# A change to a kernel

A Trainium2 kernel in raw Bass. Each change is traced through the code before it is run; then its result is given, and at the end why.

## The inputs

From the reference program:

~~~python
D_MODEL = 1024
BATCH = 1
SEQ = 512
DEPTH = 2
CTX_LEN = 256
GRID_W = 64
HEAD_DIM = 64
D_MIX = D_MODEL
GROUP_W = D_MIX // 4
Q_BLOCK = 128
ROPE_THETA = 10000.0
NORM_EPS = 1e-6
D_FF = 2816
MLA_HEADS = 4
MLA_Q_RANK = 256
MLA_KV_RANK = 128
MLA_NOPE = 64
MLA_ROPE = 32
MLA_V = 64
RWKV_HEADS = 4
RWKV_N = 64
RWKV_W_LORA = 32
RWKV_A_LORA = 32
RWKV_G_LORA = 64
RWKV_LNX_EPS = 64e-5
NA_HEADS = 4
NA_WIN_R = 8
NA_WIN_C = 16
GQA_Q_HEADS = 4
GQA_KV_HEADS = 2
MLA_COLS = MLA_Q_RANK + MLA_KV_RANK + MLA_ROPE
RWKV_COLS = 3 * GROUP_W + 2 * RWKV_W_LORA + 2 * RWKV_A_LORA + RWKV_G_LORA
NA_COLS = 3 * GROUP_W
GQA_COLS = (GQA_Q_HEADS + 2 * GQA_KV_HEADS) * HEAD_DIM
N_IN_COLS = MLA_COLS + RWKV_COLS + NA_COLS + GQA_COLS
MIX_SPLITS = [MLA_COLS, MLA_COLS + RWKV_COLS, MLA_COLS + RWKV_COLS + NA_COLS]
kernel_name = 'hybrid_parallel_group_diffusion_trunk'
~~~

The reference program's inputs, by name, type and shape:

~~~text
x: float32 [1, 512, 1024]
c: float32 [1, 1024]
ctx: float32 [1, 256, 1024]
c_ctx: float32 [1024]
w_mod: float32 [2, 1024, 9216]
b_mod: float32 [2, 9216]
norm_ffn1: float32 [2, 1024]
ffn1_w_gu: float32 [2, 1024, 5632]
ffn1_w_down: float32 [2, 2816, 1024]
norm_mix: float32 [2, 1024]
w_in: float32 [2, 1024, 2656]
w_out: float32 [2, 1024, 1024]
mla_q_norm: float32 [2, 256]
mla_kv_norm: float32 [2, 128]
mla_w_uq: float32 [2, 256, 384]
mla_w_ukv: float32 [2, 128, 512]
mla_qn: float32 [2, 96]
mla_kn: float32 [2, 96]
rwkv_shift: float32 [2, 2, 960]
rwkv_w0: float32 [2, 2, 256]
rwkv_w2: float32 [2, 2, 32, 256]
rwkv_a0: float32 [2, 2, 256]
rwkv_a2: float32 [2, 2, 32, 256]
rwkv_g2: float32 [2, 64, 256]
rwkv_k_k: float32 [2, 256]
rwkv_k_a: float32 [2, 256]
rwkv_r_k: float32 [2, 4, 64]
rwkv_lnx_g: float32 [2, 256]
rwkv_lnx_b: float32 [2, 256]
na_qn: float32 [2, 64]
na_kn: float32 [2, 64]
na_rpb: float32 [2, 4, 15, 31]
gqa_qn: float32 [2, 64]
gqa_kn: float32 [2, 64]
norm_ffn2: float32 [2, 1024]
ffn2_w_gu: float32 [2, 1024, 5632]
ffn2_w_down: float32 [2, 2816, 1024]
~~~

## The kernel

This version passes the check below. Parts that the changes do not touch are left out, as marked.

~~~python
from contextlib import ExitStack
import numpy as np
import concourse.bass as bass
from concourse import mybir
F32 = mybir.dt.float32
F32R = mybir.dt.float32r
ACT = mybir.ActivationFunctionType
ALU = mybir.AluOpType
AXX = mybir.AxisListType.X
P = 128
D_MODEL, SEQ, CTX, DEPTH, D_FF = 1024, 512, 256, 2, 2816
GRID_W, HEAD = 64, 64
# ... lines 13 to 15 left out
NTP = 784
LAT, CTXT = slice(0, SEQ), slice(SEQ, NT)
NF = D_FF // P
NFH = NF // 2
NTT = NT // P
# ... lines 21 to 24 left out
CH = 64
NCH = NT // CH
# ... lines 27 to 38 left out
CONSTS = ["ident", "ones", "ones64", "rot_g", "rot_m", "sel_kr", "ident2"]
class Signal:
    def __init__(self, sem, first=0):
        self.sem, self.base = sem, first
    def at(self, n):
        return self.base + n
    def phase_end(self, n):
        self.base += n
def build_trunk(nc, A):
    with ExitStack() as ctx:
        start = (nc.sbuf_base + 63) // 64 * 64
        R_H = start
        R_N = R_H + KD * NT * 4
        R_G = R_N + 2 * KD * NTP * 4
        R_W = R_G + 2 * NFH * NT * 4
        R_T = R_W + 6 * NFH * P * 4
        arena_size = nc.sbuf_usable_end - start
        ctx.enter_context(nc.sbuf_tensor("arena", [P, (arena_size - 64) // 4], F32))
        place = {"T": R_T}
        def at(name, shape, off, dt=F32):
            return nc.alloc_sbuf_tensor_at(name, shape, dt, offset=off)
        def tmp(name, shape, dt=F32):
            n = 4 * int(np.prod(shape[1:]))
            t = at(name, shape, place["T"], dt)
            place["T"] += (n + 31) // 32 * 32
            assert place["T"] <= start + arena_size, (name, place["T"])
            return t
        TOK = NT * 4
# ... lines 67 to 80 left out
        K_ = {n: const[:, i, :] for i, n in enumerate(CONSTS)}
# ... lines 82 to 102 left out
        ps = ctx.enter_context(nc.psum_tensor("ps", [P, 8, 512], F32))
        psf = ps[:, :, :].rearrange("p a b -> p (a b)")
# ... lines 105 to 114 left out
        def sem(name, first=0):
# ... lines 116 to 156 left out
        def split_hi(act, s, kt, use):
            act.wait_ge(raw_loaded[s].sem, 16 * use + raw_loaded[s].at(16))
            act.wait_ge(block_done[s].sem, block_done[s].at(use))
            act.activation(w_hi[s][:, 0:kt, :].rearrange("p k n -> p (k n)"), raw[s][:, 0:kt * P],
                           ACT.Copy).then_inc(hi_ready[s].sem, 1)
        def split_lo(dve, s, kt, use):
            dve.wait_ge(hi_ready[s].sem, hi_ready[s].at(use + 1))
            dve.tensor_tensor(w_lo[s][:, 0:kt, :].rearrange("p k n -> p (k n)"), raw[s][:, 0:kt * P],
                              w_hi[s][:, 0:kt, :].rearrange("p k n -> p (k n)").bitcast(F32),
                              ALU.subtract).then_inc(lo_ready[s].sem, 1)
# ... lines 167 to 171 left out
        def product(pe, s, kt, out, mov_hi, mov_lo, nt, tile_ready=None, spans=None, before=0):
            spans = spans or ([(0, 512, 0), (512, NT, 512)] if nt == NT else [(0, 512, 0)])
            for k in range(kt):
                if tile_ready is not None:
                    pe.wait_ge(tile_ready.sem, tile_ready.at(before + k + 1))
# ... lines 177 to 197 left out
        def copy_cond(act, banks):
            for w, bank in enumerate(banks):
                act.wait_ge(cond_spread.sem, cond_spread.at(w + 1))
                act.activation(cond_rows[:, w, :], psf[:, bank * 512:bank * 512 + D_MODEL],
                               ACT.Copy).then_inc(cond_copied.sem, 1)
# ... lines 203 to 208 left out
        def mod_slot(dve, l, buf, j, before, last_buf, last_uses):
            dve.wait_ge(mod_loaded[buf].sem, before * 16 + mod_loaded[buf].at(16))
# ... lines 211 to 231 left out
        def mod_finish(dve, l, bank, j0, j1, n):
            a = COLS["bmod"][0]
            for w in range(2):
                dve.tensor_tensor(mod[l][:, w, j0:j1],
                                  ps[:, bank, 2 * j0:2 * j1].rearrange("p (j w) -> p w j", w=2)[:, w, :],
                                  cols[l][:, a + j0:a + j1], ALU.add).then_inc(mod_ready.sem, 1)
# ... lines 238 to 242 left out
        def setup():
            n_setup = [0]
            with nc.Block() as block:
# ... lines 246 to 256 left out
                def _(pool):
# ... lines 258 to 261 left out
                    for k in range(1, KD - 1):
# ... lines 263 to 265 left out
                        pool.tensor_tensor(sum_sq[:, 0:NT], sum_sq[:, 0:NT], h_sq[:, :], ALU.add).then_inc(sq_summed.sem, 1)
# ... lines 267 to 277 left out
                def _(dve):
                    dve.memset(ps[:, 0:MOD_FIRST // FIRST_GROUP, :], 0.0).then_inc(mod_zeroed.sem, 1)
                    dve.wait_ge(cond_step.sem, 1)
                    dve.scalar_tensor_tensor(out=cond[:, 1, :], in0=cond[:, 0, :], scalar=1.0, in1=c_raw[:, :],
                                             op0=ALU.add, op1=ALU.mult).then_inc(cond_ready.sem, 1)
                    dve.wait_ge(cond_ready.sem, 1)
                    dve.tensor_scalar(cond[:, 2, :], cond[:, 1, :], 0.5, None, ALU.mult).then_inc(cond_ready.sem, 1)
                    for g in range(MOD_FIRST // FIRST_GROUP):
                        dve.wait_ge(mod_first_ready.sem, g + 1)
                        dve.tensor_copy(mod_row_first[:, g * 512:(g + 1) * 512], ps[:, g, :]).then_inc(mod_copied.sem, 1)
# ... lines 288 to 327 left out
        def shifts_hi(act, l, part, nt, o=0):
            act.wait_ge(moda_ready.sem, moda_ready.at(2 * o + 2))
            act.activation(hn_hi[:, :, nt:nt + 2], shifts_of(l, part), ACT.Copy).then_inc(hn_hi_ready.sem, 1)
        def shifts_lo(dve, l, part, nt, o=0):
# ... lines 332 to 335 left out
            dve.tensor_tensor(hn_lo[:, :, nt:nt + 2], shifts_of(l, part), hn_hi[:, :, nt:nt + 2].bitcast(F32),
                              ALU.subtract).then_inc(hn_lo_ready.sem, 1)
# ... lines 338 to 365 left out
        def sums_dve(dve, nt, half):
# ... lines 367 to 369 left out
            dve.tensor_tensor(sum_sq[:, 0:nt], sum_sq[:, 0:nt], h_sq[:, 0:nt], ALU.add).then_inc(sum_ready.sem, 1)
# ... lines 371 to 373 left out
        def square_residual(pool, s, tile, n, summed, first=False):
# ... lines 375 to 382 left out
            pool.tensor_tensor(sum_sq[:, 0:NT], sum_sq[:, 0:NT], h_sq[:, :], ALU.add).then_inc(sq_summed.sem, 1)
# ... lines 384 to 407 left out
        def ffn(l, which, nt, following, mod_plan=None, more=True, fresh=False, nxt=None):
# ... lines 409 to 414 left out
            with nc.Block() as block:
# ... lines 416 to 444 left out
                def _(act):
# ... lines 446 to 454 left out
                    def gate_up(i, half, last):
# ... lines 456 to 467 left out
                        act.activation(g_hi[:, bass.ds(i, 1), 0:nt].rearrange("p a t -> p (a t)"), glu[:, 0:nt],
                                       ACT.Copy).then_inc(g_hi_ready.sem, 1)
# ... lines 470 to 489 left out
                def _(dve):
# ... lines 491 to 500 left out
                    def gate_up(i, half, last):
# ... lines 502 to 508 left out
                        dve.scalar_tensor_tensor(out=tanh_g[:, 0:nt], in0=tanh_g[:, 0:nt], scalar=1.0, in1=gate[:, 0:nt],
                                                 op0=ALU.add, op1=ALU.mult).then_inc(silu_ready.sem, 1)
# ... lines 511 to 524 left out
                        dve.tensor_tensor(g_lo[:, bass.ds(i, 1), 0:nt].rearrange("p a t -> p (a t)"), glu[:, 0:nt],
                                          g_hi[:, bass.ds(i, 1), 0:nt].rearrange("p a t -> p (a t)").bitcast(F32),
                                          ALU.subtract).then_inc(g_lo_ready.sem, 1)
# ... lines 528 to 555 left out
                def _(pe):
# ... lines 557 to 570 left out
                    for half in range(2):
# ... lines 572 to 575 left out
                        def down(i, first):
                            for s in range(2):
# ... lines 578 to 581 left out
                                product(pe, s, NFH, ps_slot[s], g_hi, g_lo, nt, g_lo_ready if first and s == 0 else None,
                                        before=half * NFH)
# ... lines 584 to 689 left out
        def out_proj(l, nt, following, nxt, spread):
            pairs = KD // 2
            COND_BANKS = (4, 6)
            with nc.Block() as block:
# ... lines 694 to 703 left out
                def _(act):
                    split_hi(act, 0, KD, 0)
                    for k in range(KD):
                        act.activation(g_hi[:, k, 0:nt], mix[:, k, 0:nt], ACT.Copy).then_inc(mix_hi_ready.sem, 1)
# ... lines 708 to 720 left out
                def _(dve):
                    split_lo(dve, 0, KD, 0)
                    for k in range(KD):
                        dve.wait_ge(mix_hi_ready.sem, mix_hi_ready.at(k + 1))
                        dve.tensor_tensor(g_lo[:, k, 0:nt], mix[:, k, 0:nt], g_hi[:, k, 0:nt].bitcast(F32),
                                          ALU.subtract).then_inc(mix_lo_ready.sem, 1)
# ... lines 727 to 801 left out
        def qkv(l):
# ... lines 803 to 811 left out
            with nc.Block() as block:
# ... lines 813 to 819 left out
                def _(act):
# ... lines 821 to 840 left out
                    for gi, g in enumerate(groups):
# ... lines 842 to 846 left out
                        if gi == 0:
                            for m in range(N_PROJ):
                                act.wait_ge(proj_ready.sem, proj_ready.at(m + 1))
                                ps_proj = ps_projs[m % 2]
                                if m < 8:
                                    dst = (q_mla[m] if m < 4 else k_mla[m - 4])[0:MLA_D, :]
                                    act.activation(dst, ps_proj[0:MLA_D, :], ACT.Copy).then_inc(proj_copied.sem, 1)
                                else:
                                    act.activation(v_mla[:, 3 * (m - 8):3 * (m - 7), :].rearrange("p a b -> p (a b)"),
                                                   ps_proj, ACT.Copy).then_inc(proj_copied.sem, 1)
                            act.wait_ge(proj_copied.sem, proj_copied.at(N_PROJ))
                @block.tensor
                def _(pe):
# ... lines 860 to 866 left out
                    def sums(n):
                        tiles, rows, ones = units[n][0:3]
                        M = rows.stop
# ... lines 870 to 890 left out
                    def projections():
# ... lines 892 to 894 left out
                        for m in range(N_PROJ):
# ... lines 896 to 913 left out
                            else:
                                for j in range(3):
                                    tt = 3 * (m - 8) + j
# ... lines 917 to 940 left out
                def _(dve):
# ... lines 942 to 952 left out
                    def apply_rope(n):
# ... lines 954 to 966 left out
                        dve.tensor_tensor(tiles[0][:, LAT], rot_c[rows, r % 2, :], rot_s[rows, :],
                                          ALU.add).then_inc(roped.sem, 1)
# ... lines 969 to 987 left out
        def attention(l, nt):
# ... lines 989 to 1016 left out
            with nc.Block() as block:
# ... lines 1018 to 1065 left out
                def _(act):
                    for n in range(N + 3):
# ... lines 1068 to 1075 left out
                        if 1 <= n <= N:
# ... lines 1077 to 1081 left out
                            act.activation(probs_t[:, m % 2, k0:NT], ps_t[:, k0:NT], ACT.Copy).then_inc(probs_t_ready.sem, 1)
                        if group_end(n - 3):
# ... lines 1084 to 1086 left out
                            act.activation(mix[:, t:t + 2, qt * P:(qt + 1) * P],
                                           ps[:, 6 + m % 2, P:3 * P].rearrange("p (a b) -> p a b", b=P),
                                           ACT.Copy).then_inc(mix_ready.sem, 1)
# ... lines 1090 to 1110 left out
                def _(dve):
                    a, b = COLS["mu0"]
                    a1, b1 = COLS["mu1"]
                    dve.tensor_tensor(keep[:, :], cols[l][:, a:b], cols[l][:, a1:b1], ALU.add).then_inc(keep_ready.sem, 1)
                    dve.wait_ge(keep_ready.sem, keep_ready.at(1))
                    dve.tensor_scalar(keep[:, :], keep[:, :], -1.0, 1.0, ALU.mult, ALU.add).then_inc(keep_ready.sem, 1)
                    for n in range(N + 3):
                        if n < N:
# ... lines 1119 to 1121 left out
                            if has_bias(n):
                                b0 = (7 - 2 * qt - 1) * GRID_W
                                dve.tensor_tensor(ps_s[n % 2][:, LAT], ps_s[n % 2][:, LAT], bias[:, hd, b0:b0 + SEQ],
                                                  ALU.add).then_inc(biased.sem, 1)
# ... lines 1126 to 1130 left out
                        if 2 <= n <= N + 1:
# ... lines 1132 to 1140 left out
                            dve.tensor_scalar(o_nat[:, g % 2, hd * HEAD:(hd + 1) * HEAD], ps[:, 6 + m % 2, 0:HEAD],
                                              stats[:, 8 + m % 4:9 + m % 4], None, ALU.mult).then_inc(o_ready.sem, 1)
            for x, n in ((scores_ready, N), (biased, biases[N]), (max_ready, N), (exp_ready, N), (probs_turned, N),
                         (probs_t_ready, N), (pv_ready, N), (sum_inverted, N), (o_ready, N), (o_turned, N // 4),
                         (mix_ready, N // 4), (keep_ready, 2), (shift_step, 4 * SHIFTED)):
# ... lines 1146 to 1152 stand in the diff
        k_nat = tmp("k_nat", [P, NTT, P])
        state = tmp("state", [P, 2, CH])
        chunk_decay = tmp("chunk_decay", [P, 2, NCH])
# ... lines 1156 to 1163 stand in the diff
        a_mv = at("a_mv", [P, UNITS, P], R_G + 19 * TOK)
        b_nat = at("b_nat", [P, NTT, P], R_G + 21 * TOK)
        r_eff = at("r_eff", [P, NT], R_G)
# ... lines 1167 to 1174 stand in the diff
        f.append(tmp("f6", [P, NT]))
        y_sum = [at(f"y_sum{i}", [P, NT], R_N + (2 + i) * TOK) for i in range(2)]
        kd_sum = [at(f"kd_sum{i}", [P, NT], R_N + (KD + 2 + i) * TOK) for i in range(2)]
# ... lines 1178 to 1186 left out
        wkv_scores, wkv_masked = sem("wkv_scores"), sem("wkv_masked")
        lx_ready, lx_masked, step_ready, x_ready = sem("lx_ready"), sem("lx_masked"), sem("inv_step"), sem("x_ready")
        mv_ready, mv_copied, w_ready, w_copied = sem("mv_ready"), sem("mv_copied"), sem("w_ready"), sem("w_copied")
        chunk_ready, reff_ready, yloc_copied, trans_ready, sadd_copied = (
# ... lines 1191 to 1194 left out
        def rwkv(l, nt, following):
# ... lines 1196 to 1198 left out
            slots = [psf[:, i * 1024:i * 1024 + NT] for i in range(4)]
            GROUPS, LEVELS = 3, 6
            UG = UNITS // GROUPS
            CTX_CH = list(range(SEQ // CH, NCH))
            LAT_CH = list(range(SEQ // CH))
# ... lines 1204 to 1210 stand in the diff
                if r >= 1:
                    dve.wait_ge(features.sem, features.at(r))
                    dve.wait_ge(exps_out.sem, exps_out.at(5 * r))
                link(dve.tensor_scalar(f[2][:, :], f[0][:, :], 0.5, 0.5, ALU.mult, ALU.add))
                dve.tensor_tensor_scan(f[3][:, :], scan_ones[:, :], f[2][:, :], 0.0, ALU.mult,
                                       ALU.add).then_inc(gates_ready.sem, 1)
                dve.wait_ge(gate_tanh.sem, gate_tanh.at(2 * r + 2))
                link(dve.tensor_scalar(f[0][:, :], f[1][:, :], 0.5, 0.5, ALU.mult, ALU.add))
                dve.tensor_scalar(f[1][:, :], f[0][:, :], col("ka", hp), ka_rest[:, hp:hp + 1], ALU.mult,
                                  ALU.add).then_inc(gates_ready.sem, 1)
            def feature_products(eng, link, r, before_keys=None):
# ... lines 1222 to 1250 left out
            with nc.Block() as block:
                @block.sync
                def _(sp):
                    sp.dma_start(lora[:, :], A["lora"][l]).then_inc(lora_loaded.sem, 16)
                    sp.dma_start(scan_ones[:, :], A["scan"]).then_inc(scan_loaded.sem, 16)
                    sp.dma_start(masks[:, :, :, :], A["masks"]).then_inc(mix_loaded.sem, 16)
# ... lines 1257 to 1259 left out
                def _(act):
                    own = [0]
                    def link(ins):
                        own[0] += 1
                        ins.then_inc(a_step.sem, 1)
                        act.wait_ge(a_step.sem, a_step.at(own[0]))
                    link(act.activation(u[0:64, U_WA, :], u[0:64, U_WA, :], ACT.Tanh))
                    act.activation(u[0:64, U_GD, :], u[0:64, U_GD, :], ACT.Tanh, scale=0.5).then_inc(tanh_done.sem, 1)
                    def copy_mv(r):
                        act.wait_ge(mv_ready.sem, mv_ready.at(r + 1))
                        act.activation(a_mv[:, :, 64:128], slots[2].rearrange("p (a b) -> p a b", b=64),
                                       ACT.Copy).then_inc(mv_copied.sem, 1)
                    def gate_tanhs(r):
                        hp, d = ROUNDS[r]
                        for i in range(2):
                            act.wait_ge(lora_ready.sem, lora_ready.at(2 * r + i + 1))
                            c = 4 * i + 2 * d + hp
                            act.activation(f[i][:, :], slots[i], ACT.Tanh, scale=0.5,
                                           bias=half_bias[:, c:c + 1]).then_inc(gate_tanh.sem, 1)
                    def decays(r):
# ... lines 1280 to 1286 stand in the diff
                        if r == 0:
                            act.wait_ge(kk_raw.sem, kk_raw.at(4))
                        act.activation(bk[:, 0, :], through[:, :], ACT.Exp, scale=G_DECAY).then_inc(exps_out.sem, 1)
                        act.activation(bk_end[:, 0, :], rest[:, :], ACT.Exp, scale=-G_DECAY).then_inc(exps_out.sem, 1)
                        act.activation(chunk_decay[:, r % 2, :], f[3][:, CH - 1::CH], ACT.Exp,
                                       scale=-G_DECAY).then_inc(exps_out.sem, 1)
                    def copy_natural(r):
                        for i in range(4):
                            act.wait_ge(nat_turned.sem, nat_turned.at(4 * r + i + 1))
                            src = slots[2 + i % 2]
                            if i == 0:
                                dst = a_mv[:, :, 0:64]
# ... lines 1299 to 1301 left out
                            act.activation(dst, src, ACT.Copy).then_inc(nat_copied.sem, 1)
                    for hp in range(2):
                        act.wait_ge(kk_raw.sem, kk_raw.at(hp + 1))
                        act.activation(bk[:, hp, :], kk_n[:, hp, :], ACT.Square).then_inc(rsq_ready.sem, 1)
# ... lines 1306 to 1310 left out
                    for hp in range(2):
                        act.activation(bk[:, hp, :], bk[:, hp, :], ACT.Exp, scale=-0.5).then_inc(rsq_ready.sem, 1)
                    decays(0)
                    copy_natural(0)
                    for r, (hp, d) in enumerate(ROUNDS):
# ... lines 1316 to 1320 left out
                        for g in range(GROUPS):
                            gs = slice(g * UG, (g + 1) * UG)
                            act.wait_ge(w_ready.sem, w_ready.at(GROUPS * r + g + 1))
                            act.activation(neg_w[:, gs, :], ps[:, 2 + g, :].rearrange("p (a b) -> p a b", b=P),
                                           ACT.Copy, scale=-1.0).then_inc(w_copied.sem, 1)
                        act.wait_ge(chunk_ready.sem, chunk_ready.at(2 * r + 1))
# ... lines 1327 to 1333 stand in the diff
                    for hp in range(2):
                        act.wait_ge(fin_v.sem, fin_v.at(3 * hp + 1))
                        act.activation(f[1][:, :], f[0][:, :], ACT.Square).then_inc(fin_a.sem, 1)
                        act.wait_ge(fin_ps.sem, fin_ps.at(3 * hp + 3))
                        link(act.activation(f[2][:, :], slots[1], ACT.Ln, bias=small[:, EPS_LNX:EPS_LNX + 1],
# ... lines 1339 to 1341 left out
                def _(pe):
# ... lines 1343 to 1350 left out
                    def turn(r, m):
                        hp = ROUNDS[r][0]
                        i, tt = m // NTT, m % NTT
# ... lines 1354 to 1367 left out
                    for hp in range(2):
                        pe.wait_ge(rsq_ready.sem, rsq_ready.at(hp + 1))
                        for a, e in spans:
                            mm = pe.matmul(slots[2 + hp][:, a:e], K_["ones64"], bk[:, hp, a:e], start=True, stop=True)
                        mm.then_inc(sums_ready.sem, 1)
                    for m in range(4 * NTT):
                        turn(0, m)
# ... lines 1375 to 1390 stand in the diff
                            for g in range(GROUPS):
                                q = GROUPS * li + g
                                if li >= 1:
                                    pe.wait_ge(x_ready.sem, x_ready.at(X0 + q - GROUPS + 1))
                                if q >= 2:
                                    if q - 2 < GROUPS:
                                        pe.wait_ge(x_ready.sem, x_ready.at(X0 + q - 1))
                                    else:
# ... lines 1399 to 1413 stand in the diff
                                if r + 1 < len(ROUNDS):
                                    pe.wait_ge(gate_tanh.sem, gate_tanh.at(2 * (r + 1) + 2))
                                pe.wait_ge(mv_copied.sem, mv_copied.at(r + 1))
                            for g in range(GROUPS):
# ... lines 1418 to 1433 stand in the diff
                        for c in range(NCH):
                            tt, b = c // 2, c % 2
                            cc = slice(tt * CH, (tt + 1) * CH)
                            for j in range(2):
                                n = 2 * tt + j
                                pe.matmul(ps[hr(j), 2 + b, cc], neg_w[hr(b), n, 0:64], b_nat[hr(b), tt, hr(j)],
                                          start=True, stop=True)
                                pe.matmul(ps[hr(j), 4 + b, cc], b_nat[hr(b), tt, hr(j)], neg_w[hr(b), n, 64:128],
                                          start=True, stop=False)
# ... lines 1443 to 1454 stand in the diff
                            pe.wait_ge(state_ready.sem, state_ready.at(r * NCH + i + 1))
                            if i < NCH - 1:
                                for j in range(2):
                                    mm = pe.matmul(ps[hr(j), 2 + i % 2, 0:CH], trans[hr(j), c, :], state[hr(j), i % 2, :],
                                                   start=True, stop=True)
                                mm.then_inc(state_mm.sem, 1)
                            if i == 0:
                                pe.wait_ge(yloc_copied.sem, yloc_copied.at(r + 1))
                                pe.wait_ge(reff_ready.sem, reff_ready.at(r + 1))
                            for j in range(2):
                                mm = pe.matmul(slots[0][hr(j), c * CH:(c + 1) * CH], state[hr(j), i % 2, :],
# ... lines 1466 to 1491 left out
                def _(dve):
                    own = [0]
                    def link(ins):
                        own[0] += 1
                        ins.then_inc(v_step.sem, 1)
                        dve.wait_ge(v_step.sem, v_step.at(own[0]))
# ... lines 1498 to 1505 left out
                    dve.tensor_scalar(u[0:64, U_GD, :], u[0:64, U_GD, :], 0.5, 0.5, ALU.mult,
                                      ALU.add).then_inc(tanh_done.sem, 1)
                    def scale_keys():
                        for hp in range(2):
                            dve.wait_ge(rsq_ready.sem, rsq_ready.at(2 + hp + 1))
                            dve.tensor_tensor(kk_n[:, hp, :], kk_n[:, hp, :], bk[:, hp, :], ALU.mult).then_inc(kk_raw.sem, 1)
                        dve.wait_ge(kk_raw.sem, kk_raw.at(4))
                    dve.wait_ge(scan_loaded.sem, scan_loaded.at(16))
                    gates(dve, link, 0)
# ... lines 1515 to 1535 stand in the diff
                        for li in range(1, LEVELS):
                            for g in range(GROUPS):
# ... lines 1538 to 1544 stand in the diff
                            for g in range(GROUPS):
                                gs = slice(g * UG, (g + 1) * UG)
                                dve.wait_ge(step_ready.sem, step_ready.at(S0 + GROUPS * (li - 1) + g + 1))
# ... lines 1548 to 1556 stand in the diff
                        i2 = K_["ident2"][:, 0:CH].rearrange("p (a b) -> p a b", a=1).broadcast_to([P, NCH, CH])
                        cd = chunk_decay[:, r % 2, :].rearrange("p (a b) -> p a b", b=1).broadcast_to([P, NCH, CH])
                        dve.wait_ge(exps_out.sem, exps_out.at(5 * r + 5))
                        link(dve.tensor_tensor(trans[:, :, :], i2, cd, ALU.mult))
                        dve.wait_ge(chunk_ready.sem, chunk_ready.at(2 * r + 1))
                        dve.tensor_tensor(trans[:, :, :].rearrange("p (t b) c -> p t b c", b=2), by_chunk(2),
# ... lines 1563 to 1569 stand in the diff
                            dve.tensor_tensor(state[:, (i + 1) % 2, :], ps[:, 2 + i % 2, 0:CH], s_add[:, c, :],
                                              ALU.add).then_inc(state_ready.sem, 1)
                        dve.wait_ge(y_ready.sem, y_ready.at(r + 1))
                        dve.wait_ge(yloc_copied.sem, yloc_copied.at(r + 1))
                        if d == 0:
                            dve.tensor_tensor(y_sum[hp][:, :], slots[0], y_loc[:, :], ALU.add).then_inc(round_done.sem, 1)
                        else:
                            link(dve.tensor_tensor(y_loc[:, :], slots[0], y_loc[:, :], ALU.add))
                            dve.tensor_tensor(y_sum[hp][:, :], y_sum[hp][:, :], y_loc[:, :],
                                              ALU.add).then_inc(round_done.sem, 1)
                        dve.wait_ge(round_done.sem, round_done.at(r + 1))
                    for hp in range(2):
# ... lines 1582 to 1584 left out
                        dve.scalar_tensor_tensor(out=f[0][:, :], in0=slots[0], scalar=-1.0 / HEAD, in1=y_sum[hp][:, :],
                                                 op0=ALU.mult, op1=ALU.add).then_inc(fin_v.sem, 1)
# ... lines 1587 to 1595 left out
                        dve.tensor_tensor(mix[:, 2 + hp, :], f[0][:, :], slots[3], ALU.mult).then_inc(fin_v.sem, 1)
                    own_v[0] = own[0]
                @block.gpsimd
                def _(pool):
                    own = [0]
                    def link(ins):
                        own[0] += 1
                        ins.then_inc(p_step.sem, 1)
                        pool.wait_ge(p_step.sem, p_step.at(own[0]))
                    for r in range(1, len(ROUNDS)):
                        feature_products(pool, link, r)
                    own_p[0] = own[0]
            LINKS_A = 1 + 2 + 2
# ... lines 1609 to 1615 stand in the diff
                         (state_ready, 4 * NCH), (state_mm, 4 * (NCH - 1)), (y_ready, 4), (round_done, 4),
                         (fin_ps, 6), (fin_v, 6), (fin_a, 4)):
                x.phase_end(n)
# ... lines 1619 to 1660 left out
    A = {}
# ... lines 1662 to 1710 left out
def constants():
    f = np.float32
    eye = np.eye(P, dtype=f)
# ... lines 1714 to 1716 left out
        at = offset
# ... lines 1718 to 1726 left out
    ident2 = np.zeros((P, P), f)
# ... lines 1728 to 1730 left out
    A = {"consts": np.ascontiguousarray(np.stack([mats[n] for n in CONSTS], 1))}
# ... lines 1732 to 1739 left out
    def table(axes):
        c, s = [], []
        for axis, w in axes:
            hf = w // 2
            inv = (f(10000.0) ** (-np.arange(hf, dtype=f) / f(hf))).astype(f)
            ang = (pos[axis][None, :] * inv[:, None]).astype(f)
            c += [np.cos(ang)] * 2
            s += [np.sin(ang)] * 2
        return np.concatenate(c, 0).astype(f), np.concatenate(s, 0).astype(f)
    cg, sg = table([("row", 32), ("col", 32)] * 2)
    cm, sm = table([("row", 16), ("col", 16)])
# ... lines 1751 to 1765 stand in the diff
            hi_, lo_ = (i // m) % 2 == 1, (i // m) % 2 == 0
# ... lines 1767 to 1773 stand in the diff
    from concourse.bass_utils import run_bass_kernel_spmd
    arrays = layout(**{k: np.asarray(v) for k, v in inputs.items()})
    nc = bacc.Bacc("TRN2", target_bir_lowering=False, num_devices=1)
    A = {n: nc.dram_tensor(n, a.shape, mybir.dt.from_np(a.dtype), kind="ExternalInput").ap()
         for n, a in arrays.items()}
# ... lines 1779 to 1782 left out
    return np.ascontiguousarray(y.transpose(2, 1, 0)).reshape(1, SEQ, D_MODEL)
~~~

## The check

Each version is built for the chip and then run in the instruction-level simulator with its race detector on. The run must end, and the outputs must be finite and agree with the reference within bounds. A version can fail by a data race, a semaphore race, a deadlock, NaN or inf, wrong values, a read of memory that it has not written, or a refusal by the build. The simulator fills memory that was never written with NaN and refuses most reads of bytes that still belong to an earlier tile. The race detector takes semaphore waits and drains, with what follows from them, as order. Queue order serves between TensorE's matmuls and transposes, except in the row-tile case below; on another engine it does not order a compute instruction's write after an earlier compute instruction's read, whatever the distance. It also counts as data races, when nothing orders them, two engines on one PSUM bank and 32-partition quadrant, reads included; two matmuls from different row tiles of one tiling mode into one bank and quadrant; and two Pool instructions in which different Q7 cores both read or both write the same 16 partitions, the cores being counted from each operand's start partition. A wait on an engine's compute instruction covers its earlier compute instructions. Most reads of SBUF or PSUM bytes last written under another tensor's name are refused, padding included.

## Change 1, to the kernel above

~~~diff
--- before.py
+++ after.py
@@ -1146,7 +1146,7 @@
                 x.phase_end(n)
         place["T"] = T0
         N_MASK = 11
-        masks = tmp("masks", [P, 2, N_MASK, P])
+        masks = tmp("masks", [P, 2, N_MASK, CH])
         scan_ones = tmp("scan_ones", [P, NT])
         kk_n = tmp("kk_n", [P, 2, NT])
         lora = tmp("lora", [P, 512])
@@ -1156,8 +1156,8 @@
         half_bias = tmp("half_bias", [P, 8])
         ka_rest = tmp("ka_rest", [P, 2])
         UNITS = 2 * NTT
-        x_inv = at("x_inv", [P, UNITS, P], R_G)
-        xt_inv = at("xt_inv", [P, UNITS, P], R_G + 2 * TOK)
+        x_inv = at("x_inv", [P, UNITS, CH], R_G)
+        xt_inv = at("xt_inv", [P, UNITS, CH], R_G + 2 * TOK)
         ar = at("ar", [P, 3, NT], R_G + 12 * TOK)
         bk = at("bk", [P, 2, NT], R_G + 15 * TOK)
         bk_end = at("bk_end", [P, 2, NT], R_G + 17 * TOK)
@@ -1167,8 +1167,8 @@
         y_loc = at("y_loc", [P, NT], R_G + TOK)
         trans = at("trans", [P, NCH, CH], R_G + 2 * TOK)
         s_add = at("s_add", [P, NCH, CH], R_G + 3 * TOK)
-        sc = at("sc", [P, UNITS, 4, P], R_W)
-        lx = at("lx", [P, UNITS, P], R_W + 8 * TOK)
+        sc = at("sc", [P, UNITS, 4, CH], R_W)
+        lx = at("lx", [P, UNITS, CH], R_W + 8 * TOK)
         neg_w = at("neg_w", [P, UNITS, P], R_W + 8 * TOK)
         v_rw = at("v_rw", [P, NTT, P], R_W + 10 * TOK)
         f = [at(f"f{i}", [P, NT], R_N + (KD + k) * TOK) for i, k in enumerate((0, 1, 4, 5, 6, 7))]
@@ -1204,7 +1204,10 @@
             ORDER = [CTX_CH + LAT_CH, CTX_CH[::-1] + LAT_CH[::-1]]
             hr = lambda j: slice(64 * j, 64 * j + 64)
             by_chunk = lambda bank: ps[:, bank:bank + 2, 0:NTT * CH].rearrange("p b (t c) -> p t b c", c=CH)
+            chunked = lambda x: x.rearrange("p (t b c) -> p t b c", b=2, c=CH)
             spans = ((0, 512), (512, NT))
+            def score_banks(tt):
+                return 2 * (tt % 2), 256 * (tt // 2 % 2)
             def gates(dve, link, r):
                 hp, d = ROUNDS[r]
                 dve.wait_ge(gate_tanh.sem, gate_tanh.at(2 * r + 1))
@@ -1280,7 +1283,7 @@
                         hp, d = ROUNDS[r]
                         before, through, rest = (f[4], f[3], f[5]) if d == 0 else (f[5], f[6], f[4])
                         if r >= 1:
-                            act.wait_ge(wkv_scores.sem, wkv_scores.at(r * UNITS))
+                            act.wait_ge(wkv_scores.sem, wkv_scores.at(r * NTT))
                         act.wait_ge(exps_in.sem, exps_in.at(r + 1))
                         act.activation(ar[:, 0, :], before[:, :], ACT.Exp, scale=-G_DECAY).then_inc(exps_out.sem, 1)
                         act.activation(ar[:, 1 + r % 2, :], through[:, :], ACT.Exp, scale=-G_DECAY).then_inc(exps_out.sem, 1)
@@ -1327,7 +1330,7 @@
                         act.activation(s_add[:, :, :].rearrange("p (t b) c -> p t b c", b=2), by_chunk(4),
                                        ACT.Copy).then_inc(sadd_copied.sem, 1)
                         act.wait_ge(chunk_ready.sem, chunk_ready.at(2 * r + 2))
-                        act.activation(y_loc[:, :], slots[0], ACT.Copy).then_inc(yloc_copied.sem, 1)
+                        act.activation(chunked(y_loc), by_chunk(0), ACT.Copy).then_inc(yloc_copied.sem, 1)
                         if r + 1 < len(ROUNDS):
                             copy_natural(r + 1)
                     act.preload_act_table_set("natural_log_exp_and_others")
@@ -1375,16 +1378,17 @@
                     for r, (hp, d) in enumerate(ROUNDS):
                         if r >= 1:
                             pe.wait_ge(round_done.sem, round_done.at(r))
-                        for n in range(UNITS):
-                            tt, j = n // 2, n % 2
-                            t = slice(tt * P, (tt + 1) * P)
-                            if n >= 4:
-                                pe.wait_ge(wkv_masked.sem, wkv_masked.at(r * UNITS + n - 3))
+                        for tt in range(NTT):
+                            if tt >= 4:
+                                pe.wait_ge(wkv_masked.sem, wkv_masked.at(r * NTT + tt - 3))
+                            bank, o = score_banks(tt)
                             for i in range(2):
-                                mm = pe.matmul(ps[:, n % 4, i * 256:(i + 1) * 256], bk[hr(j), i, t],
-                                               ar[hr(j), 0:2 + r % 2:1 + r % 2, t], start=True, stop=True)
+                                for j, b in ((0, 0), (1, 1), (0, 1), (1, 0)):
+                                    c = slice(tt * P + b * CH, tt * P + (b + 1) * CH)
+                                    mm = pe.matmul(ps[hr(b), bank + j, o + i * P:o + (i + 1) * P], bk[hr(j), i, c],
+                                                   ar[hr(j), 0:2 + r % 2:1 + r % 2, c], start=True, stop=True)
                             mm.then_inc(wkv_scores.sem, 1)
-                        pe.wait_ge(wkv_masked.sem, wkv_masked.at((r + 1) * UNITS))
+                        pe.wait_ge(wkv_masked.sem, wkv_masked.at((r + 1) * NTT))
                         pe.wait_ge(nat_copied.sem, nat_copied.at(4 * r + 4))
                         X0, M0, S0 = r * GROUPS * LEVELS, r * GROUPS * (LEVELS - 1), r * GROUPS * (LEVELS - 1)
                         for li in range(LEVELS):
@@ -1399,15 +1403,18 @@
                                         pe.wait_ge(lx_masked.sem, lx_masked.at(M0 + q - 1 - GROUPS))
                                 for i in range(UG):
                                     n = g * UG + i
-                                    mm = pe.matmul(ps[:, 6 + q % 2, i * P:(i + 1) * P], sc[:, n, 0, :],
-                                                   K_["ident"] if li == 0 else x_inv[:, n, :], start=True, stop=True)
+                                    for b in range(2):
+                                        mm = pe.matmul(ps[hr(b), 6 + q % 2, i * CH:(i + 1) * CH], sc[hr(b), n, 0, :],
+                                                       K_["ident"][hr(b), hr(b)] if li == 0 else x_inv[hr(b), n, :],
+                                                       start=True, stop=True)
                                 mm.then_inc(lx_ready.sem, 1)
                             if li == 0:
                                 if r + 1 < len(ROUNDS):
                                     low_rank(r + 1)
                                 for n in range(UNITS):
-                                    mm = pe.matmul(slots[2][:, n * 64:(n + 1) * 64], sc[:, n, 2, :],
-                                                   v_rw[:, n // 2, hr(n % 2)], start=True, stop=True)
+                                    for b in range(2):
+                                        mm = pe.matmul(slots[2][hr(b), n * CH:(n + 1) * CH], sc[hr(b), n, 2, :],
+                                                       v_rw[hr(b), n // 2, hr(n % 2)], start=True, stop=True)
                                 mm.then_inc(mv_ready.sem, 1)
                                 continue
                             if li == 1:
@@ -1418,16 +1425,20 @@
                                 pe.wait_ge(lx_masked.sem, lx_masked.at(M0 + GROUPS * (li - 1) + g + 1))
                                 for i in range(UG):
                                     n = g * UG + i
+                                    o = slice(i * CH, (i + 1) * CH)
                                     if li < LEVELS - 1:
-                                        pe.matmul(ps[:, g, i * P:(i + 1) * P], xt_inv[:, n, :], lx[:, n, :], start=True,
-                                                  stop=True)
-                                    mm = pe.matmul(ps[:, 3 + g, i * P:(i + 1) * P], lx[:, n, :], xt_inv[:, n, :],
-                                                   start=True, stop=True)
+                                        for b in range(2):
+                                            pe.matmul(ps[hr(b), g, o], xt_inv[hr(b), n, :], lx[hr(b), n, :], start=True,
+                                                      stop=True)
+                                    for b in range(2):
+                                        mm = pe.matmul(ps[hr(b), 3 + g, o], lx[hr(b), n, :], xt_inv[hr(b), n, :],
+                                                       start=True, stop=True)
                                 mm.then_inc(step_ready.sem, 1)
                         pe.wait_ge(x_ready.sem, x_ready.at(X0 + GROUPS * LEVELS))
                         for n in range(UNITS):
-                            mm = pe.matmul(psf[:, 1024 + n * P:1024 + (n + 1) * P], xt_inv[:, n, :], a_mv[:, n, :],
-                                           start=True, stop=True)
+                            for b in range(2):
+                                mm = pe.matmul(psf[hr(b), 1024 + n * P:1024 + (n + 1) * P], xt_inv[hr(b), n, :],
+                                               a_mv[hr(b), n, :], start=True, stop=True)
                             if n % UG == UG - 1:
                                 mm.then_inc(w_ready.sem, 1)
                         pe.wait_ge(w_copied.sem, w_copied.at(GROUPS * (r + 1)))
@@ -1443,12 +1454,17 @@
                                 mm = pe.matmul(ps[hr(j), 4 + b, cc], k_nat[hr(b), tt, hr(j)], v_rw[hr(b), tt, hr(j)],
                                                start=False, stop=True)
                         mm.then_inc(chunk_ready.sem, 1)
-                        for n in range(UNITS):
-                            tt, j = n // 2, n % 2
-                            t = slice(tt * P, (tt + 1) * P)
-                            pe.matmul(slots[3][hr(j), t], neg_w[:, n, 0:64], sc[:, n, 1, :], start=True, stop=True)
-                            pe.matmul(slots[0][hr(j), t], neg_w[:, n, 64:128], sc[:, n, 1, :], start=True, stop=False)
-                            mm = pe.matmul(slots[0][hr(j), t], v_rw[:, tt, hr(j)], sc[:, n, 3, :], start=False, stop=True)
+                        for c in range(NCH):
+                            tt, b = c // 2, c % 2
+                            cc = slice(tt * CH, (tt + 1) * CH)
+                            for j in range(2):
+                                n = 2 * tt + j
+                                pe.matmul(ps[hr(j), 6 + b, cc], neg_w[hr(b), n, 0:64], sc[hr(b), n, 1, :], start=True,
+                                          stop=True)
+                                pe.matmul(ps[hr(j), b, cc], neg_w[hr(b), n, 64:128], sc[hr(b), n, 1, :], start=True,
+                                          stop=False)
+                                mm = pe.matmul(ps[hr(j), b, cc], v_rw[hr(b), tt, hr(j)], sc[hr(b), n, 3, :], start=False,
+                                               stop=True)
                         mm.then_inc(chunk_ready.sem, 1)
                         pe.wait_ge(trans_ready.sem, trans_ready.at(r + 1))
                         for i, c in enumerate(ORDER[d]):
@@ -1515,21 +1531,23 @@
                     feature_products(dve, link, 0, scale_keys)
                     dve.wait_ge(mix_loaded.sem, mix_loaded.at(16))
                     for r, (hp, d) in enumerate(ROUNDS):
-                        for n in range(UNITS):
-                            dve.wait_ge(wkv_scores.sem, wkv_scores.at(r * UNITS + n + 1))
-                            dve.tensor_tensor(sc[:, n, :, :].rearrange("p a b -> p (a b)"), ps[:, n % 4, :],
-                                              masks[:, d, 0:4, :].rearrange("p a b -> p (a b)"),
-                                              ALU.mult).then_inc(wkv_masked.sem, 1)
-                        dve.wait_ge(wkv_masked.sem, wkv_masked.at((r + 1) * UNITS))
+                        for tt in range(NTT):
+                            bank, o = score_banks(tt)
+                            dve.wait_ge(wkv_scores.sem, wkv_scores.at(r * NTT + tt + 1))
+                            dve.tensor_tensor(sc[:, 2 * tt:2 * tt + 2, :, :].rearrange("p n a b -> p n (a b)"),
+                                              ps[:, bank:bank + 2, o:o + 4 * CH],
+                                              masks[:, d:d + 1, 0:4, :].rearrange("p o a b -> p o (a b)").broadcast_to(
+                                                  [P, 2, 4 * CH]), ALU.mult).then_inc(wkv_masked.sem, 1)
+                        dve.wait_ge(wkv_masked.sem, wkv_masked.at((r + 1) * NTT))
                         M0, S0 = r * GROUPS * (LEVELS - 1), r * GROUPS * (LEVELS - 1)
-                        eye = K_["ident"].rearrange("p (a b) -> p a b", a=1).broadcast_to([P, UG, P])
+                        eye = K_["ident2"][:, 0:CH].rearrange("p (a b) -> p a b", a=1).broadcast_to([P, UG, CH])
                         def mask(i):
-                            return masks[:, d, i:i + 1, :].broadcast_to([P, UG, P])
+                            return masks[:, d, i:i + 1, :].broadcast_to([P, UG, CH])
                         for g in range(GROUPS):
                             gs = slice(g * UG, (g + 1) * UG)
                             dve.tensor_tensor(xt_inv[:, gs, :], sc[:, gs, 0, :], mask(5), ALU.mult)
                             dve.wait_ge(lx_ready.sem, lx_ready.at(r * GROUPS * LEVELS + g + 1))
-                            link(dve.tensor_tensor(x_inv[:, gs, :], ps[:, 6 + g % 2, :].rearrange("p (a b) -> p a b", b=P),
+                            link(dve.tensor_tensor(x_inv[:, gs, :], ps[:, 6 + g % 2, 0:UG * CH].rearrange("p (a b) -> p a b", b=CH),
                                                    mask(4), ALU.mult))
                             dve.tensor_tensor(xt_inv[:, gs, :], xt_inv[:, gs, :], eye, ALU.add)
                             dve.tensor_tensor(x_inv[:, gs, :], x_inv[:, gs, :], eye, ALU.add).then_inc(x_ready.sem, 1)
@@ -1538,7 +1556,7 @@
                                 q = GROUPS * li + g
                                 gs = slice(g * UG, (g + 1) * UG)
                                 dve.wait_ge(lx_ready.sem, lx_ready.at(r * GROUPS * LEVELS + q + 1))
-                                dve.tensor_tensor(lx[:, gs, :], ps[:, 6 + q % 2, :].rearrange("p (a b) -> p a b", b=P),
+                                dve.tensor_tensor(lx[:, gs, :], ps[:, 6 + q % 2, 0:UG * CH].rearrange("p (a b) -> p a b", b=CH),
                                                   mask(5 + li), ALU.mult).then_inc(lx_masked.sem, 1)
                             if li == 1 and r + 1 < len(ROUNDS):
                                 gates(dve, link, r + 1)
@@ -1548,9 +1566,9 @@
                                 dve.wait_ge(x_ready.sem, x_ready.at(r * GROUPS * LEVELS + GROUPS * (li - 1) + g + 1))
                                 if li < LEVELS - 1:
                                     dve.tensor_tensor(x_inv[:, gs, :], x_inv[:, gs, :],
-                                                      ps[:, g, :].rearrange("p (a b) -> p a b", b=P), ALU.subtract)
+                                                      ps[:, g, 0:UG * CH].rearrange("p (a b) -> p a b", b=CH), ALU.subtract)
                                 dve.tensor_tensor(xt_inv[:, gs, :], xt_inv[:, gs, :],
-                                                  ps[:, 3 + g, :].rearrange("p (a b) -> p a b", b=P),
+                                                  ps[:, 3 + g, 0:UG * CH].rearrange("p (a b) -> p a b", b=CH),
                                                   ALU.subtract).then_inc(x_ready.sem, 1)
                         dve.memset(state[:, 0, :], 0.0).then_inc(state_ready.sem, 1)
                         dve.wait_ge(w_ready.sem, w_ready.at(GROUPS * (r + 1)))
@@ -1563,7 +1581,7 @@
                                           trans[:, :, :].rearrange("p (t b) c -> p t b c", b=2),
                                           ALU.add).then_inc(trans_ready.sem, 1)
                         dve.wait_ge(chunk_ready.sem, chunk_ready.at(2 * r + 2))
-                        dve.tensor_tensor(r_eff[:, :], slots[3], ar[:, 1 + r % 2, :], ALU.add).then_inc(reff_ready.sem, 1)
+                        dve.tensor_tensor(chunked(r_eff), by_chunk(6), chunked(ar[:, 1 + r % 2, :]), ALU.add).then_inc(reff_ready.sem, 1)
                         dve.wait_ge(sadd_copied.sem, sadd_copied.at(r + 1))
                         for i, c in enumerate(ORDER[d][:-1]):
                             dve.wait_ge(state_mm.sem, state_mm.at(r * (NCH - 1) + i + 1))
@@ -1609,7 +1627,7 @@
             for x, n in ((lora_loaded, 16), (scan_loaded, 16), (mix_loaded, 16), (a_step, LINKS_A), (v_step, own_v[0]), (p_step, own_p[0]),
                          (tanh_done, 2), (kk_raw, 4), (rsq_ready, 4), (sums_ready, 2), (lora_ready, 8), (gate_tanh, 8),
                          (gates_ready, 8), (exps_in, 4), (exps_out, 20), (features, 4), (nat_turned, 16), (nat_copied, 16),
-                         (wkv_scores, 4 * UNITS), (wkv_masked, 4 * UNITS), (lx_ready, 4 * GROUPS * LEVELS),
+                         (wkv_scores, 4 * NTT), (wkv_masked, 4 * NTT), (lx_ready, 4 * GROUPS * LEVELS),
                          (lx_masked, 4 * GROUPS * (LEVELS - 1)), (step_ready, 4 * GROUPS * (LEVELS - 1)),
                          (x_ready, 4 * GROUPS * LEVELS), (mv_ready, 4), (mv_copied, 4), (w_ready, 4 * GROUPS), (w_copied, 4 * GROUPS),
                          (chunk_ready, 8), (reff_ready, 4), (yloc_copied, 4), (trans_ready, 4), (sadd_copied, 4),
@@ -1751,15 +1769,14 @@
     o, z = np.ones((64, SEQ), f), np.zeros((64, SEQ), f)
     pad = np.zeros((32, SEQ), f)
     A["rope"] = np.ascontiguousarray(np.stack([cg, sg, np.concatenate([o, cm, pad]), np.concatenate([z, sm, pad])], 1))
-    i = np.arange(P)
-    same = (i[:, None] // CH) == (i[None, :] // CH)
+    i = np.arange(CH)
     scan = np.ones((P, NT), f)
     scan[:, ::CH] = 0
     A["scan"] = scan
     M = []
     for d in range(2):
         before = (i[:, None] < i[None, :]) if d == 0 else (i[:, None] > i[None, :])
-        strict, incl = same & before, same & (before | (i[:, None] == i[None, :]))
+        strict, incl = before, before | (i[:, None] == i[None, :])
         lv = []
         for m in (1, 2, 4, 8, 16, 32):
             blk = (i[:, None] // (2 * m)) == (i[None, :] // (2 * m))
@@ -1767,7 +1784,7 @@
             q = blk & (hi_[:, None] & lo_[None, :] if d == 0 else lo_[:, None] & hi_[None, :])
             lv.append(q)
         M.append(np.stack([strict, incl, strict, incl, -1.0 * lv[0], -1.0 * lv[0].T] + lv[1:]))
-    A["masks"] = np.ascontiguousarray(np.stack(M).astype(f).transpose(2, 0, 1, 3))
+    A["masks"] = np.ascontiguousarray(np.tile(np.stack(M).astype(f).transpose(2, 0, 1, 3), (2, 1, 1, 1)))
     return A
 def kernel(**inputs):
     import concourse.bacc as bacc
~~~

### Trace

**Step 1. Hunks in order.**
- `masks` shrinks to `[P, 2, N_MASK, CH]`.
- `x_inv` and `xt_inv` become `[P, UNITS, CH]` at R_G and R_G + 2·TOK.
- `sc` becomes `[P, UNITS, 4, CH]` at R_W, and `lx` becomes `[P, UNITS, CH]` at R_W + 8·TOK.
- New helpers `chunked` and `score_banks(tt)`, the latter returning a bank pair and a column offset.
- ACT `decays`: the wait on `wkv_scores` counts NTT per round. `y_loc` is copied from `by_chunk(0)`.
- PE scores: a loop over tt, eight 64-row matmuls each, into banks `bank + j`, with one increment per tt.
- PE inverse, mv, step and w products: split by `b` into 64-partition halves.
- PE local output: a loop over chunks, into banks `6 + b` and `b`.
- DVE masking: one instruction per tt over two banks. `eye` and `mask` become CH wide, and the PSUM reads are `0:UG * CH`.
- DVE `r_eff` reads `by_chunk(6)`.
- `phase_end` counts become 4·NTT.
- Host masks are 64×64, tiled twice over partitions.

**Step 2. Sizes and aliases.** NT = 768 (SEQ 512 + CTX 256), so NTT = 6, NCH = 12, UNITS = 12, UG = 4 and TOK = 3072 bytes. `x_inv` is 12·64·4 = 3072 bytes = 1 TOK, so it now ends before `y_loc` at R_G + TOK. `xt_inv` is 1 TOK at 2·TOK, under `trans`, with `s_add` beyond it. `sc` is 12·4·64·4 = 12288 bytes = 4 TOK, well below `lx` at 8·TOK. Every tensor shrinks, so space is not at risk. Host masks: the stack is (2, 11, 64, 64), transposed to (64, 2, 11, 64) and tiled to (128, 2, 11, 64), which equals the SBUF shape.

**Step 3. Row tiles in the scores.** Do two row tiles meet in one bank and quadrant? The lines are `pe.matmul(ps[hr(b), bank + j, ...], bk[hr(j), i, c], ...)`. The row tile follows j and the column tile follows b. With bank = 0, j = 0 writes bank 0 and j = 1 writes bank 1. With bank = 2 they write banks 2 and 3. Row tile 0 keeps to even banks and row tile 1 to odd ones, so the `bank + j` index closes this.

**Step 4. Scores against masking.** `score_banks` returns `2 * (tt % 2), 256 * (tt // 2 % 2)`. By hand:
- tt = 0: banks 0, 1, columns 0–255.
- tt = 1: banks 2, 3, columns 0–255.
- tt = 2: banks 0, 1, columns 256–511.
- tt = 3: banks 2, 3, columns 256–511.
- tt = 4: banks 0, 1, columns 0–255.
- tt = 5: banks 2, 3, columns 0–255.

PE waits only under `if tt >= 4`, for `wkv_masked.at(r * NTT + tt - 3)`. DVE waits for `wkv_scores.at(r * NTT + tt + 1)` and reads `ps[:, bank:bank + 2, o:o + 4 * CH]`.

Can DVE read tt = 0 while PE writes tt = 2? In round 0, PE finishes tt = 0 and raises `wkv_scores` to 1. DVE passes its wait for 1 and reads banks 0 and 1 on all 128 partitions. PE goes on to tt = 1 with no wait, then tt = 2 with no wait, writing banks 0 and 1, partitions 0–63 and 64–127. The columns are disjoint, but bank and quadrants are the same. DVE's read of tt = 0 is announced only by `wkv_masked` value 1, which PE first awaits before tt = 4. Nothing orders the pair.

**Step 5. Do later trips repair it?** At tt = 4 PE waits for `wkv_masked` 1, so DVE has finished tt = 0. The overwritten columns 0–255 are therefore safe byte for byte. DVE's read of tt = 2, also from banks 0 and 1, gives value 3 and is not awaited. PE's tt = 4 is unordered with it as well. At tt = 5 the wait is for 2, while DVE's tt = 3 read of banks 2 and 3 gives 4. The same holds for tt = 1 against tt = 3.

The removed code used `n % 4` with a wait on `n - 3`. Each unit had a whole bank, and its reader was finished before reuse. The new depth of four tiles has only two bank pairs under it. The column offset separates bytes, not banks. The PSUM page of the Trainium skill says that a different address in the same bank and quadrant still collides and that guarding goes by bank × quadrant. The check counts such a pair as a data race.

Could an unseen line order them? The printed PE loop from `for tt in range(NTT)` to its `mm.then_inc` is complete in the diff, and so is DVE's loop. The race stands.

**Step 6. Inverse products.** `ps[hr(b), 6 + q % 2, ...]` takes `sc[hr(b), n, 0, :]`, so row tile b and column tile b go together. Different row tiles write different quadrants. The mv, step and w products follow the same diagonal. The identity operand `K_["ident"][hr(b), hr(b)]` is a 64×64 identity on the right partitions. All four accesses close on the `hr(b)` output slice.

**Step 7. Local output.** `ps[hr(j), 6 + b, cc]` and `ps[hr(j), b, cc]` take operands on `hr(b)`: row tile b writes banks 6 + b and b only. The accumulating pair is start=True and then start=False back to back, so no other start in that bank and quadrant falls between them. cc reaches 384 columns, inside a bank. `by_chunk(0)` and `by_chunk(6)` read `0:NTT * CH` of two banks and map (t, b, c) to token order, matching `chunked`. The later state products into `slots[0]` use row tile j on partitions j. They follow `pe.wait_ge(yloc_copied.sem, yloc_copied.at(r + 1))`, whose copy followed `chunk_ready` 2r + 2. That is ordered.

**Step 8. Operands and counts.** `chunked(y_loc)` and `chunked(r_eff)` call rearrange on the tensor itself rather than on a slice. The Bass notation shows `tensor.rearrange`, so no refusal is seen. The masking product has one PSUM input, and its mask is broadcast to `[P, 2, 256]`, matching `sc[:, 2 * tt:2 * tt + 2]` flattened to (2, 256). `eye` from `ident2` columns 0–63 is used as a stacked 64-wide identity, as the `trans` code uses it. Signals give 6 increments per round and 24 over four, equal to 4·NTT, and ACT's `r * NTT` covers all scores of earlier rounds. No deadlock appears.

**Step 9. Weighing.** The algebra, row tiles, aliases and counts hold. The one fault is in the score phase: PE writes tt = 2 into banks 0 and 1 with no order against DVE's read of tt = 0 from them, first in round 0 and again for each later pair. The absence of order does not depend on the schedule. The forecast is a PSUM bank conflict reported as a data race.

Verdict before the run: it fails with a data race (chance of passing: 4 in 100).

### Result

The version failed with a data race.

~~~text
PsumBankConflict: PSUM bank conflict (core 0): DVE READ(ps) and the earlier PE WRITE(ps) both use PSUM bank 0, partitions 0-31, and nothing orders them: the earlier instruction is PE instruction #5276 and engine DVE is only synchronized with PE instructions through #5263.
Prior Instruction I-5853 :  PE Matmult out=[dt.float32@ps_set+384:[[4096, 64], [1, 128]]] in=[dt.float32@ar_116_set+256:[[2304, 64], [768, 2], [1, 64]], dt.float32@bk_117_set+1024:[[1536, 64], [1, 64]]] start_tensor_calc=True stop_tensor_calc=True tile_size=(64, 64) tile_position=(0, 0) 
Current Instruction I-8861 : DVE TensorTensor wait:S[wkv_scores]>=1 out=[dt.float32@sc_125_set:[[3072, 128], [1, 512]]] in=[dt.float32@ps_set:[[4096, 128], [512, 2], [1, 256]], dt.float32@masks_105_set:[[1408, 128], [0, 2], [1, 256]]] op=AluOpType.mult  update:S[wkv_masked]++1
~~~

## Trying a fix

Steps 4 and 5 found this: DVE's wait `wkv_scores`>=1 marks tt = 0, and PE I-5853 at `ps_set+384` is tt = 2, column 256 + 128 of bank 0. Before tt, PE must await the masking of tt - 2, the last reader of that bank pair.

~~~diff
--- before.py
+++ after.py
@@ -1380,6 +1380,6 @@
                             pe.wait_ge(round_done.sem, round_done.at(r))
                         for tt in range(NTT):
-                            if tt >= 4:
-                                pe.wait_ge(wkv_masked.sem, wkv_masked.at(r * NTT + tt - 3))
+                            if tt >= 2:
+                                pe.wait_ge(wkv_masked.sem, wkv_masked.at(r * NTT + tt - 1))
                             bank, o = score_banks(tt)
                             for i in range(2):
~~~

At tt = 2 PE now awaits value 1, at tt = 5 value 4, so each bank pair is read before its next write. DVE raises those values from scores 0 to tt - 2 alone, so no cycle arises, and the totals stay 4·NTT. The later half-tile products alternate banks or stay diagonal, with waits between phases. The remaining risk is a fault there, or in left-out lines, that the first report hid; a pass is likely. Chance of passing: 88 in 100.

The patched version passed the check.

The run confirms that the masking wait closes the reported pair and that no other fault shows in the check; the patched version was not run on a chip. The patch cures the fault. It gives up PE's lead of four score tiles: tile tt now waits for the masking of tt - 2. The offset `256 * (tt // 2 % 2)` stays in the code but no longer allows any overlap. The printed code shows no other place to mend.

## Why change 1 failed

The deciding rule is the PSUM page's: order between two engines goes by bank and 32-partition quadrant, so disjoint columns do not help. Before the change, four whole banks stood under a wait four units deep. The change kept the depth of four with only two bank pairs under it.

A chip would be harmed when the two overlap (not run): the page measures `PSUM_COLLISION` and mostly wrong reads for TensorE writing against VectorE reading one bank and quadrant, disjoint columns included.

The trace in hindsight. Steps 4 and 5 decided the case by listing the banks for tt = 0 to 5 and setting them beside the wait values. The patched version keeps the split inverse, local-output and `chunked` code, so its pass settles the doubts of steps 6 to 8 for the check: the row-tile placement, the rearrange on a tensor and the broadcast mask all build and run. Step 8 took the layout of `ident2` from its use in the `trans` code, since the lines filling it are left out; the passing outputs support that reading.

To carry over. When several tiles of a PSUM ring are packed into one bank at different columns, recount the producer's wait by banks and quadrants: a write of one tile and another engine's read of a different tile in the same bank and quadrant must be ordered, one way or the other.
